# A change to a kernel

A Trainium2 kernel in raw Bass. Each change is traced through the code before it is run; then its result is given, and at the end why.

## The inputs

From the reference program:

~~~python
D_MODEL = 1024
BATCH = 1
SEQ = 128
DEPTH = 2
DEC_BATCH = 1
DEC_SEQ = 512
PAST_LEN = 128
GRID_W = 64
ROPE_THETA = 10000.0
EPS = 1e-6
Q_BLOCK = 128
N_BRANCH = 4
BRANCH_W = D_MODEL // 4
GDN_HEADS = 4
GDN_DK = BRANCH_W // GDN_HEADS
GDN_DV = BRANCH_W // GDN_HEADS
GDN_CHUNK = 64
CONV_K = 5
DIFF_HEADS = 4
DIFF_DV = BRANCH_W // DIFF_HEADS
DIFF_DQK = DIFF_DV // 2
SGU_GROUPS = 4
SGU_DIM = BRANCH_W // SGU_GROUPS
SPATIAL_CHUNK = 128
GQA_HEADS = 4
GQA_KV_HEADS = 2
GQA_DH = BRANCH_W // GQA_HEADS
N_GROUPS = 4
EXPERTS_PER_GROUP = 4
N_EXPERTS = N_GROUPS * EXPERTS_PER_GROUP
TOP_K_INNER = 2
D_EXPERT = D_MODEL // 4
IN_COLS = sum(IN_WIDTHS)
kernel_name = 'hybrid_diffusion_prefix_trunk'
~~~

The reference program's inputs, by name, type and shape:

~~~text
x_prompt: float32 [1, 128, 1024]
x_sample: float32 [1, 512, 1024]
state_gdn: float32 [1, 2, 2, 4, 64, 64]
cache_diff_k: float32 [1, 2, 128, 4, 64]
cache_diff_v: float32 [1, 2, 128, 4, 64]
cache_gqa_k: float32 [1, 2, 128, 2, 64]
cache_gqa_v: float32 [1, 2, 128, 2, 64]
c: float32 [1, 1024]
c_ctx: float32 [1024]
ada_w: float32 [2, 1024, 6144]
ada_b: float32 [2, 6144]
norm1: float32 [2, 1024]
norm2: float32 [2, 1024]
w_in: float32 [2, 1024, 6928]
gdn_conv: float32 [2, 5, 768]
gdn_a_log: float32 [2, 2, 4]
gdn_dt_bias: float32 [2, 2, 4]
gdn_norm: float32 [2, 64]
diff_lambda: float32 [2, 4, 32]
diff_norm: float32 [2, 64]
sgu_norm: float32 [2, 256]
sgu_ws: float32 [2, 4, 128, 128]
sgu_b: float32 [2, 4, 128]
gqa_qnorm: float32 [2, 64]
gqa_knorm: float32 [2, 64]
w_branch: float32 [2, 4, 256, 1024]
w_out: float32 [2, 1024, 1024]
moe_wg: float32 [2, 1024, 4]
moe_bg: float32 [2, 4]
moe_we: float32 [2, 1024, 16]
moe_be: float32 [2, 16]
moe_w1: float32 [2, 16, 1024, 256]
moe_w3: float32 [2, 16, 1024, 256]
moe_w2: float32 [2, 16, 256, 1024]
final_norm: float32 [1024]
~~~

## The kernel

This version passes the check below. Parts that the changes do not touch are left out, as marked.

~~~python
import math
from contextlib import ExitStack
import numpy as np
import concourse.bass as bass
from concourse import mybir
F32 = mybir.dt.float32
I32 = mybir.dt.int32
ALU = mybir.AluOpType
ACT = mybir.ActivationFunctionType
AX = mybir.AxisListType
P = 128
D = 1024
KD = D // P
DEPTH = 2
CTX, LAT = 128, 512
T = CTX + LAT
NT = T // P
EPS = 1e-6
GRID_W = 64
H = 4
DK = 64
# ... lines 22 to 26 left out
TOK_COLS = 2064
GATE_COL = QKV_COLS + TOK_COLS
C_GATE, C_AB, C_QB, C_KB, C_VB, C_U, C_V, C_QD, C_KD, C_VD = 0, 256, 272, 528, 784, 1040, 1296, 1552, 1808, 1936
NE, NG, EPG, FE = 16, 4, 4, 256
HS = 64
HU = 36
# ... lines 33 to 47 left out
    parts, at, where = [], 0, {}
# ... lines 49 to 74 left out
        ar, ac = row[:, None] * inv[None, :], col[:, None] * inv[None, :]
# ... lines 76 to 79 left out
    put("first", np.tile(4.0 - np.arange(4), (P, 1)))
# ... lines 81 to 94 left out
PTOK = MODB + 4 * D
MERGED = PTOK
OT = PTOK + NT * D
QPRE = PTOK + NT * TOK_COLS
OALL = QPRE + NQKV * CONV_IN
RING = OALL + NT * D
RING_WORDS = 12288
TMP = RING + RING_WORDS
ARENA = max(TMP + 2048, NS * 6144 + 6400)
class Own:
    def __init__(self, eng, sem):
        self.eng, self.sem, self.n = eng, sem, {}
    def tell(self, ins, sem):
        self.n[sem.name] = self.n.get(sem.name, 0) + 1
        ins.then_inc(sem, 1)
        self.eng.wait_ge(sem, self.n[sem.name])
    def link(self, ins):
        self.tell(ins, self.sem)
    def send(self, ins, sem):
        self.n[sem.name] = self.n.get(sem.name, 0) + 1
        ins.then_inc(sem, 1)
    def settle(self, sem):
        self.eng.wait_ge(sem, self.n[sem.name])
def build(nc, a, outs, where):
    ctx = ExitStack()
    ds = bass.ds
    with ctx:
# ... lines 122 to 128 left out
        slots = sb("slots", [P, NT * 2], I32)
        slot_cols = sb("slot_cols", [P, MT, 1], I32)
        slot_ids = slot_cols[:, :, :].rearrange("p j o -> p (j o)")
        wrow = sb("wrow", [P, HU + 1, 1], I32)
        slot_col = sb("slot_col", [P, NT * 2, 1], I32)
        psum = ctx.enter_context(nc.psum_tensor("psum", [P, 8, 512], F32))
        mod_rows = nc.dram_tensor("mod_rows", [DEPTH, 2, 6 * D], F32).ap()
# ... lines 136 to 138 left out
        decay_dram = nc.dram_tensor("decay_rows", [2 * H, LAT], F32).ap()
# ... lines 140 to 143 left out
        def ar(at, *shape):
            n = int(np.prod(shape))
            v = arena[:, at:at + n]
            if len(shape) == 2:
                v = v.rearrange("p (a b) -> p a b", b=shape[1])
            elif len(shape) == 3:
                v = v.rearrange("p (a b c) -> p a b c", b=shape[1], c=shape[2])
            return v
        def sm(at, *shape):
            n = int(np.prod(shape))
            v = small[:, at:at + n]
            if len(shape) == 2:
                v = v.rearrange("p (a b) -> p a b", b=shape[1])
            elif len(shape) == 3:
                v = v.rearrange("p (a b c) -> p a b c", b=shape[1], c=shape[2])
            return v
        def bank(i, n=1):
            return psum[:, i:i + n, :].rearrange("p a b -> p (a b)")
# ... lines 162 to 181 left out
        def bc(v, shape, axis):
            return v.unsqueeze(axis).broadcast_to([P, *shape])
        eps_col = sm(0, 1)
# ... lines 185 to 191 left out
        def load_ada_rows(eng, layer, i0, n, bias, norm, gain, sem):
            for c in range(4):
                q = slice(CT * c, CT * (c + 1))
                src = a["ada_b"][ds(layer, 1), i0 * D:(i0 + n) * D].rearrange("a (i c j) -> c (a i) j", i=n, c=4)[c]
                eng.dma_start(bias[q, :, :], src.partition_broadcast(CT)).then_inc(sem, 16)
                if norm:
                    src = a[norm][ds(layer, 1), :].rearrange("a (c j) -> c (a j)", c=4)[c]
                    eng.dma_start(gain[q, :], src.partition_broadcast(CT)).then_inc(sem, 16)
        def load_ada_half(sp, layer, i, kh, slot, sem):
            src = a["ada_w"][ds(layer, 1), kh * 512:(kh + 1) * 512, i * D:(i + 1) * D]
            sp.dma_start(slot, src.rearrange("a (k p) n -> p (a k) n", p=P)).then_inc(sem, 16)
# ... lines 203 to 216 left out
        def store_ada(sp, layer, i0, n, src, sem):
            dst = mod_rows[ds(layer, 1), :, i0 * D:(i0 + n) * D].rearrange("a s (i c j) -> s c (a i) j", i=n, c=4)
            for st in range(2):
                sp.dma_start(dst[st], src[st:P:CT, :, :]).then_inc(sem, 16)
# ... lines 221 to 226 left out
        def copy_cols(own, b, done):
            for i in range(2):
                src = psum[:, b, 2 * i * P:2 * (i + 1) * P].rearrange("p (w c s) -> p s c w", w=2, c=4)[:, 0:2]
                own.send(nc.vector.tensor_copy(mcol[:, 2 * i:2 * i + 2, :].rearrange("p s (c w) -> p s c w", c=4), src), done)
        def row_of(layer, st, at):
            return mod_rows[ds(layer, 1), st, at:at + D].rearrange("a n -> (a n)").partition_broadcast(P)
        N_NAMES = ("h_out gate_w w0 w1 w2 own_a own_v std xm nt_ps nt_done proj_ps evac_a evac_v aw rows_in mod_ps "
                   "row_done stored_mod ")
        X_NAMES = "f1 st0 st1 xt_ps xt_done h_ps sig hdn ht_ps ht_done y_ps y_v g2 fused "
        PN = sems("first", N_NAMES + "ctx_in lat_in ident_in consts_in cond_loaded sig cond_ready aw0 aw1 aw2 aw3 rows0_in mod0_ps row0_done "
                           "cols_ps cols")
        XN = sems("next", N_NAMES + X_NAMES)
        W = {n: ctx.enter_context(nc.semaphore(n)) for n in "gl_ps gl_done gw0 gw1 gs0 gs1 gs2".split()}
        XF = sems("last", X_NAMES + "gain own_a own_v std done out")
        G = sems("gdn", "conv_in tiny_in own_a own_v own_p conv sig silu sq ssq sqrt qkn tr_ps tr_done ab_abs "
# ... lines 242 to 252 stand in the diff
        ptok = ar(PTOK, NT, TOK_COLS)
        qpre = ar(QPRE, NQKV, CONV_IN)
        slotN = ada_slot(OALL)
        rowsN, biasN, gainN = ar(OALL + 4096, 3, 256), ar(MODB, 3, 256), ar(TMP + 2048, 256)
# ... lines 257 to 260 left out
        for n, (at, w) in enumerate(chunks):
# ... lines 262 to 269 left out
        HT = T // 2
# ... lines 271 to 284 left out
        def load_later_chunks(sp, S, layer):
# ... lines 286 to 296 left out
            sp.wait_ge(S["xm"], NT)
# ... lines 298 to 304 left out
        def evacuate(i, copy):
            n, kind, x0, x1, x2 = items[i]
            src = psum[:, 4 + i % 4, :]
# ... lines 308 to 312 left out
        def turn_tile(pe, S, t):
            pe.wait_ge(S["xm"], t + 1)
# ... lines 315 to 320 left out
        def project_all(pe, S, turned):
            def project(i, k0, k1):
                n, kind, x0, x1, x2 = items[i]
                first = i == 0 or items[i - 1][0] != n
# ... lines 325 to 371 left out
            own.tell(nc.vector.tensor_scalar(xm2[:, t % 2, :], h[:, t, :], rstd[:, t:t + 1], None, ALU.mult), S["xm"])
# ... lines 373 to 388 left out
        with nc.Block() as block:
            @block.sync
            def _(sp):
                sp.dma_start(ar(0, KD), a["c_ctx"].rearrange("(k p) -> p k", p=P),
                             allow_slow_non_contiguous=True).then_inc(PN["cond_loaded"], 16)
                sp.dma_start(ar(KD, KD), a["c"][0].rearrange("(k p) -> p k", p=P),
                             allow_slow_non_contiguous=True).then_inc(PN["cond_loaded"], 16)
# ... lines 396 to 463 left out
        def move_gates(sp, l, items):
            for i in items:
# ... lines 466 to 470 left out
                half = (part % 2) * HT
# ... lines 472 to 476 left out
        def gate_filler(pe, l, first):
            issued = [first]
            def fill(n):
                for _ in range(min(n, GITEMS * KD - issued[0])):
# ... lines 481 to 487 left out
                    f, half = (part // 2) * P, (part % 2) * HT
# ... lines 489 to 506 left out
        for l in range(DEPTH):
            qkv = ar(MODB, NQKV, CONV_OUT)
            o_all = ar(OALL, NT, D)
# ... lines 510 to 554 left out
            def half(x, s, which):
# ... lines 556 to 581 left out
            with nc.Block() as block:
                @block.sync
                def _(sp):
                    clear(sp, "first" if l == 0 else "next")
                    clear(sp, "gathers")
                    for k in range(CONV):
                        sp.dma_start(convw[:, k, :], a["gdn_conv"][ds(l, 1), k, :].rearrange("a (c p) -> p (a c)", p=P),
                                     allow_slow_non_contiguous=True).then_inc(G["conv_in"], 16)
# ... lines 590 to 791 left out
                def _(act):
# ... lines 793 to 803 left out
                    for c in range(4):
# ... lines 805 to 809 left out
                        own.tell(nc.scalar.activation(sig[:, c % 2, :], bank(2 * (c % 2), 2)[:, 0:CONV_OUT], ACT.Sqrt,
                                                      bias=eps64_col if c < 2 else eps_col,
                                                      scale=float(DK) if c < 2 else 1.0), G["sqrt"])
# ... lines 813 to 831 left out
                    def load_decays(step):
                        act.wait_ge(G["grow_out"], 16)
                        act.wait_ge(G["mm"], 2 * step)
                        for d, t in enumerate(tiles_of(step)):
                            rows = decay_dram[H * d:H * (d + 1), (t - 1) * P:t * P]
# ... lines 837 to 875 left out
                def _(v):
# ... lines 877 to 944 left out
                    for d in range(2):
                        for q in range(BW - 1):
                            r, rows = later(d, q)
# ... lines 948 to 1013 left out
                def _(g):
# ... lines 1015 to 1024 left out
                    g.wait_ge(G["tr_done"], NT)
# ... lines 1026 to 1059 left out
            vcb, vcd = ar(g0 + 5376, 256), ar(g0 + 5632, 128)
            kcb, kcd = ar(g0 + 5760, 256), ar(g0 + 6016, 128)
            E2 = [ar(g0 + 6144, 2, 640), ar(TMP, 2, 640)]
            PT = [ar(g0 + 7424, 5, P), ar(TMP + 1280, 5, P)]
            ws = ar(g0 + 8064, H, P)
            wsT = ar(g0 + 8576, H, P)
            vn = ar(g0 + 9088, NT, 256)
            qdn = ar(g0 + 10368, NT, 384)
            rt1 = ar(MODB, NT, 512)
            rt2 = ar(MODB + 2560, 512)
# ... lines 1070 to 1076 stand in the diff
            lsum, neglam = sm(664, 2), sm(666, 1)
            qss = sm(668, NT * 6)
            vss = sm(700, NT)
            bT = sm(706, H)
            mx, lsm, rl = sm(712, 2), sm(766, 2, 2), sm(740, 2, 4)
# ... lines 1082 to 1087 stand in the diff
            units = [(t, j, u) for t in range(NT) for j in HEADS for u in range(2 if j < H else 1)]
            att_items = [(t, j) for t in range(NT) for j in HEADS]
            NI = len(att_items)
            DIFF_DONE = att_items.index((NT - 1, H - 1)) + 1
            units_of = [[n for n, x in enumerate(units) if x[:2] == item] for item in att_items]
# ... lines 1093 to 1095 left out
            def load_branch(sp, i):
# ... lines 1097 to 1099 left out
                src = a["w_branch"][ds(l, 1), n, :, c * 512:(c + 1) * 512]
                if n < H - 1:
                    sp.dma_start(wbr[i % 4], src.rearrange("a (k p) n -> p (a k) n", p=P)).then_inc(wM[i % 4], 16)
                else:
                    for kv in range(2):
                        sp.dma_start(wbr[i % 4][kv * DK:(kv + 1) * DK], src[:, kv * P:(kv + 1) * P, :]
# ... lines 1106 to 1122 stand in the diff
                    sp.dma_start(bT, a["sgu_b"][ds(l, 1)].rearrange("a g p -> p (a g)"),
                                 allow_slow_non_contiguous=True).then_inc(B["in_b"], 16)
                    sp.dma_start(ws, a["sgu_ws"][ds(l, 1)].rearrange("a g p q -> p (a g) q")).then_inc(B["in_ws"], 16)
                    for dst, src in ((kcb, a["cache_diff_k"]), (vcb, a["cache_diff_v"]), (kcd, a["cache_gqa_k"]),
                                     (vcd, a["cache_gqa_v"])):
                        sp.dma_start(dst, src[0, ds(l, 1)].rearrange("a s h d -> (a s) (h d)")).then_inc(B["in_ws"], 16)
                    for dst, src in ((outs["dk"], ptok[:, 0, C_KB:C_KB + 256]), (outs["dv"], ptok[:, 0, C_VB:C_VB + 256]),
                                     (outs["gv"], ptok[:, 0, C_VD:C_VD + 128])):
                        sp.dma_start(dst[0, ds(l, 1)].rearrange("a s h d -> (a s) (h d)"), src).then_inc(B["ctx_out"], 16)
# ... lines 1132 to 1140 left out
                def _(pe):
# ... lines 1142 to 1147 left out
                    ins.then_inc(B["wt_ps"], 1)
                    fill(ATT_HEAD[1])
                    pe.wait_ge(B["wt_done"], 1)
                    pe.wait_ge(B["vn"], 1)
                    for g in range(H):
                        if g >= 2:
                            pe.wait_ge(B["z_done"], g - 1)
                        nc.tensor.matmul(psum[:, 2 + g % 2, 0:NT * DK], wsT[:, g, :],
                                         vn[:, :, g * DK:(g + 1) * DK], start=True, stop=True).then_inc(B["z_ps"], 1)
                    for i, t in enumerate((0, None, 1, 2, 3, 4)):
# ... lines 1158 to 1160 left out
                        if i >= 1:
                            pe.wait_ge(B["tr_done"], i)
# ... lines 1163 to 1175 left out
                    pe.wait_ge(B["tr_done"], 6)
                    pe.wait_ge(B["z_done"], H)
                    def scores(i):
# ... lines 1179 to 1183 left out
                        nk = P if units[pair[0]][0] == 0 else 5 * P
                        for k0 in range(0, nk, 512):
                            k1 = min(k0 + 512, nk)
                            for n in pair:
# ... lines 1188 to 1195 left out
                                ins = nc.tensor.matmul(bank(2 * (n % 2), 2)[:, k0:k1], qk[base:base + w, chunk, qcol:qcol + P],
                                                       qk[base:base + w, kchunk, kcol + k0:kcol + k1], start=True, stop=True)
                                if k1 == nk:
                                    ins.then_inc(B["sc_ps"], 1)
                    def turn_p(i):
                        t, j = att_items[i]
                        pe.wait_ge(B["comb"], i + 1)
# ... lines 1203 to 1208 stand in the diff
                    def values(i):
                        t, j = att_items[i]
                        nkt = 1 if t == 0 else 5
                        pe.wait_ge(B["pt_done"], i + 1)
                        if i:
                            pe.wait_ge(B["o_done"], outs_of(i))
# ... lines 1215 to 1229 stand in the diff
                        if i + 1 < NI:
# ... lines 1231 to 1238 stand in the diff
                    fill(GITEMS * KD)
                @block.scalar
                def _(act):
                    own = Own(act, B["own_a"])
                    evac = gate_evacuator(act, own, l, GDN_ITEMS)
                    own.tell(nc.scalar.activation(osq, o_all[:, :, 0:256], ACT.Square), B["osq"])
                    evac(GDN_FILL // KD)
                    act.wait_ge(B["oreduced"], 1)
                    own.tell(nc.scalar.activation(oss, oss, ACT.Sqrt, bias=eps_col, scale=1.0 / DK), B["ostd"])
# ... lines 1248 to 1254 left out
                    act.wait_ge(B["wt_ps"], 1)
# ... lines 1256 to 1271 left out
                    act.wait_ge(B["lam_e"], 1)
                    own.tell(nc.scalar.activation(lsum, lsum, ACT.Exp), B["lam"])
                    evac(ATT_PRE // KD)
                    def exps(i):
                        for u, n in enumerate(units_of[i]):
                            nk = P if units[n][0] == 0 else 5 * P
                            act.wait_ge(B["mx"], n + 1)
                            if i >= 2:
                                act.wait_ge(B["pt_ps"], i - 1)
                                act.wait_ge(B["rl"], i - 1)
                            own.send(nc.scalar.activation(E2[i % 2][:, u, 0:nk], bank(2 * (n % 2), 2)[:, 0:nk], ACT.Exp,
                                                          bias=mx[:, n % 2:n % 2 + 1], accum_out=lsm[:, i % 2, u:u + 1]),
                                     B["e"])
                    exps(0)
                    for i, (t, j) in enumerate(att_items):
                        nk = P if t == 0 else 5 * P
                        if i + 1 < len(att_items):
                            exps(i + 1)
# ... lines 1290 to 1301 stand in the diff
                    own = Own(v, B["own_v"])
                    vec = nc.vector
                    v.wait_ge(B["osq"], 1)
                    own.tell(vec.tensor_reduce(oss, osq.rearrange("p t (h d) -> p (t h) d", h=H), AX.X, ALU.add), B["oreduced"])
                    v.wait_ge(B["sq"], 1)
                    own.tell(vec.tensor_reduce(qss, rt1[:, :, 0:384].rearrange("p t (h d) -> p t h d", h=6), AX.X, ALU.add),
                             B["rstd_in"])
                    own.link(vec.tensor_tensor(vn, ptok[:, :, C_V:C_V + 256], ptok[:, :, C_V:C_V + 256], ALU.mult))
# ... lines 1310 to 1316 stand in the diff
                        xq = ptok[:, t, C_QD:C_QD + 256].rearrange("p (a c d) -> p a c d", a=2, c=2)
                        oq_ = qdn[:, t, 0:256].rearrange("p (c a d) -> p a c d", a=2, c=2)
                        own.link(vec.tensor_tensor(oq_, xq, qg.unsqueeze(1).unsqueeze(1).broadcast_to([P, 2, 2, DK]),
                                                   ALU.mult))
                        own.tell(vec.tensor_tensor(qdn[:, t, 256:384].rearrange("p (h d) -> p h d", h=2), x[:, 4:6, :],
                                                   bc(kg, [2, DK], 1), ALU.mult), B["qd_ready"])
# ... lines 1323 to 1334 left out
                    own.tell(vec.tensor_reduce(lsum, lprod, AX.X, ALU.add), B["lam_e"])
                    for g in range(H):
                        v.wait_ge(B["z_ps"], g + 1)
                        own.tell(vec.scalar_tensor_tensor(
                            o_all[:, :, 512 + g * DK:512 + (g + 1) * DK],
                            psum[:, 2 + g % 2, 0:NT * DK].rearrange("p (t d) -> p t d", t=NT), bT[:, g:g + 1],
                            ptok[:, :, C_U + g * DK:C_U + (g + 1) * DK], ALU.add, ALU.mult), B["z_done"])
# ... lines 1342 to 1348 stand in the diff
                            v.wait_ge(B["sc_ps"], n + 1)
                            if n >= 2:
                                v.wait_ge(B["e"], n - 1)
                            own.send(vec.tensor_reduce(mx[:, n % 2:n % 2 + 1], bank(2 * (n % 2), 2)[:, 0:nk], AX.X,
                                                       ALU.max, negate=True), B["mx"])
                    def combine(i):
                        t, j = att_items[i]
                        nk = P if t == 0 else 5 * P
                        v.wait_ge(B["e"], units_of[i][-1] + 1)
                        if i >= 2:
                            v.wait_ge(B["o_done"], outs_of(i - 1))
                        r, sums, E_ = rl[:, i % 2, :], lsm[:, i % 2, :], E2[i % 2]
                        if j < H:
# ... lines 1362 to 1418 stand in the diff
                    gt = nc.gpsimd.tensor_tensor
                    own.tell(gt(rt1[:, :, 0:384], ptok[:, :, C_QD:C_QD + 384], ptok[:, :, C_QD:C_QD + 384], ALU.mult), B["sq"])
                    g.wait_ge(B["rstd_in"], 1)
                    for t in range(1, NT):
                        for heads, d, x, co, si in ((16, 32, ptok[:, t, C_QB:C_QB + 512], cb, sb_),
# ... lines 1424 to 1444 left out
            oT = ar(OT, KD, T)
# ... lines 1446 to 1472 left out
            sel1, sel2, assign = sm(360, NT, 16), sm(440, NT, 16), sm(520, NT + 1, 16)
# ... lines 1474 to 1505 left out
            def load_up(u, parts=(0, 1)):
                at = HU if u == 0 and l + 1 == DEPTH else unit_of(u)
                for i in parts:
                    rows = (w1r, w3r)[i]
# ... lines 1510 to 1531 left out
            def merge_sync(sp):
# ... lines 1533 to 1541 left out
                def load_out(half):
                    src = a["w_out"][ds(l, 1), half * 512:(half + 1) * 512, :]
# ... lines 1544 to 1549 left out
                def load_first_expert():
                    sp.wait_ge(M["out_ps"], 2 * NT)
                    for i, name in enumerate(("moe_w1", "moe_w3")):
                        sp.dma_start(wup[0][:, i * 2048:(i + 1) * 2048].rearrange("p (k n) -> p k n", k=KD),
                                     a[name][ds(l, 1), 0, :, :].rearrange("a (p k) n -> p (a k) n", p=P))\
                          .then_inc(M["early"], 16)
                def store_tokens(t):
                    sp.wait_ge(M["xm"], t + 1)
                    sp.dma_start(tok_rows[t * P:(t + 1) * P, :], xm5[:, t, :]).then_inc(M["stored"], 16)
# ... lines 1559 to 1572 left out
                sp.wait_ge(M["tr_done"], NT)
# ... lines 1574 to 1578 left out
                sp.dma_start(lrow, a["layer_consts"][ds(l, 1), :, 2:3].rearrange("a p c -> p (a c)"),
                             allow_slow_non_contiguous=True).then_inc(M["w_in"], 16)
                sp.dma_start(wge[:, :, 0:4], a["moe_wg"][ds(l, 1)].rearrange("a (k p) n -> p (a k) n", p=P)).then_inc(M["w_in"], 16)
                sp.dma_start(wge[:, :, 4:20], a["moe_we"][ds(l, 1)].rearrange("a (k p) n -> p (a k) n", p=P)).then_inc(M["w_in"], 16)
                sp.dma_start(bge[:, 0:4], a["moe_bg"][ds(l, 1)].rearrange("a n -> (a n)").partition_broadcast(P)).then_inc(M["w_in"], 16)
                sp.dma_start(bge[:, 4:20], a["moe_be"][ds(l, 1)].rearrange("a n -> (a n)").partition_broadcast(P)).then_inc(M["w_in"], 16)
                for dst, at in ((scale_f, 4 * D), (shift_f, 3 * D)):
                    for st in range(2):
                        src = mod_rows[ds(l, 1), st, at:at + D].rearrange("a (k p) -> p (a k)", p=P)
                        sp.dma_start(dst[:, st, :], src, allow_slow_non_contiguous=True).then_inc(M["w_in"], 16)
# ... lines 1589 to 1613 left out
                sp.wait_ge(M["stored"], 16 * NT)
            def experts_sync(sp):
# ... lines 1616 to 1626 left out
                if last:
                    for t in range(NT):
                        sp.wait_ge(X["done"], t + 1)
                        dst = outs["y_prompt"][0] if t == 0 else outs["y_sample"][0, (t - 1) * P:t * P, :]
                        sp.dma_start(dst, fout[:, t, :]).then_inc(X["out"], 16)
# ... lines 1632 to 1635 left out
                    load_chunk(sp, X, l + 1, 2)
                    sp.wait_ge(X["fused"], NT)
                    load_later_chunks(sp, X, l + 1)
            def merge_tensor(pe):
# ... lines 1640 to 1647 stand in the diff
                    n, c, f, half = gparts[i]
# ... lines 1649 to 1656 stand in the diff
                        ins = nc.tensor.matmul(psum[:, 4 + i % 4, 0:HT], wbr[slot][:, k, f * P:(f + 1) * P],
                                               oT[:, 2 * n + k, half * HT:(half + 1) * HT], start=(k == 0), stop=(k == 1))
                    ins.then_inc(M["up_ps"], 1)
                def output(i):
# ... lines 1661 to 1663 left out
                    for k in range(KD):
                        if i == 0 and k % 4 == 0:
                            pe.wait_ge(M["sum"], len(gparts) - 4 * PARTS if k == 0 else len(gparts))
# ... lines 1667 to 1669 left out
                def turn_h(t):
                    pe.wait_ge(M["h_new"], 2 * t + 2)
                    if t >= 1:
                        pe.wait_ge(M["ht_done"], t)
# ... lines 1674 to 1676 left out
                def logits(t):
                    pe.wait_ge(M["ht_done"], t + 1)
# ... lines 1679 to 1682 left out
                    ins.then_inc(M["lg_ps"], 1)
# ... lines 1684 to 1694 left out
                pe.wait_ge(M["tr_done"], NT)
# ... lines 1696 to 1713 left out
                pe.wait_ge(M["assign"], 1)
                totals = psum[:, 0, 0:(NT + 1) * 16]
                nc.tensor.matmul(totals, c_("before"), assign.rearrange("p t e -> p (t e)"), start=True, stop=False)
# ... lines 1717 to 1720 left out
                ins.then_inc(M["rank_ps"], 1)
# ... lines 1722 to 1724 left out
                pe.wait_ge(M["one_hot"], 1)
# ... lines 1726 to 1730 left out
                ins.then_inc(M["map_ps"], 1)
# ... lines 1732 to 1735 left out
            def experts_tensor(pe):
# ... lines 1737 to 1744 left out
                def up(j):
# ... lines 1746 to 1749 left out
                    if j >= 2:
                        pe.wait_ge(X["ht_done"], j - 1)
# ... lines 1752 to 1764 left out
                def down(j):
                    pe.wait_ge(X["ht_done"], j + 1)
# ... lines 1767 to 1789 left out
                        turn_hidden(j)
                if not last:
                    project_all(pe, X, 0)
            def merge_scalar(act):
# ... lines 1794 to 1802 stand in the diff
                    act.wait_ge(lM[j % 3], 16 * (j // 3 + 1))
                    if i >= 2:
                        act.wait_ge(M["prod"], i - 1)
                    own.send(nc.scalar.activation(sg[:, i % 2, :], lgt[j % 3][:, f, half * HT:(half + 1) * HT],
                                                  ACT.Sigmoid), M["sig"])
                act.wait_ge(M["up_ps"], len(gparts))
                for t in range(NT):
                    act.wait_ge(M["h_new"], 2 * t + 2)
                    own.link(nc.scalar.activation(junk2, h[:, t, :], ACT.Square, accum_out=ss[:, t:t + 1]))
                    own.tell(nc.scalar.activation(rstd[:, t:t + 1], ss[:, t:t + 1], ACT.Sqrt, bias=eps_col,
                                                  scale=1.0 / D), M["std"])
                    if t < NT - 1:
                        act.wait_ge(M["ht_ps"], t + 1)
                        if t >= 2:
                            act.wait_ge(M["lg_ps"], t - 1)
                        own.tell(nc.scalar.activation(hT2[t % 2].rearrange("p k t -> p (k t)"), bank(2, 2), ACT.Copy),
                                 M["ht_done"])
                act.wait_ge(M["e_in"], 1)
                own.tell(nc.scalar.activation(m4, m4, ACT.Exp), M["e_out"])
                act.wait_ge(M["e2_in"], 1)
                own.tell(nc.scalar.activation(ee, ee, ACT.Exp), M["e2_out"])
            def experts_scalar(act):
                def evac_x(j):
# ... lines 1826 to 1828 left out
                    nc.scalar.activation(xgT[:, j % 2, :], bank(0, 2), ACT.Copy).then_inc(X["xt_done"], 1)
# ... lines 1830 to 1833 left out
                for j in range(MT + 1):
# ... lines 1835 to 1843 left out
                    if j < MT:
# ... lines 1845 to 1847 left out
                        nc.scalar.activation(hT, psum[:, 2 + j % 2, 0:256], ACT.Copy)\
                            .then_inc(X["ht_done"], 1)
# ... lines 1850 to 1882 left out
                        copy_turned(act, own, X, t - 1)
                    copy_turned(act, own, X, NT - 1)
                    copy_even(act, own, X)
# ... lines 1886 to 1893 stand in the diff
                    if i >= 2:
                        v.wait_ge(M["sum"], i - 1)
                    own.send(vec.tensor_tensor(pr[:, i % 2, 0:HT], sg[:, i % 2, :], psum[:, 4 + i % 4, 0:HT],
                                               ALU.mult), M["prod"])
                link(vec.memset(assign[:, NT, :], 0.0))
                v.wait_ge(M["g1"], 32)
                v.wait_ge(M["h_in"], 16)
                v.wait_ge(M["sum"], len(gparts))
# ... lines 1902 to 1927 left out
                v.wait_ge(M["lg_ps"], NT - 1)
# ... lines 1929 to 1933 left out
                own.tell(vec.tensor_copy(hT2[(NT - 1) % 2].rearrange("p k t -> p (k t)"), bank(2, 2)), M["ht_done"])
                scale_rows(NT - 1)
                v.wait_ge(M["lg_ps"], NT)
                scaled_logits(NT - 1)
                first = bc(c_("first"), [NT, 4], 1)
# ... lines 1939 to 1949 left out
                own.tell(vec.tensor_tensor(m4, gl, bc(gmax, [NT, 4], 2), ALU.subtract), M["e_in"])
# ... lines 1951 to 1957 left out
                own.tell(vec.tensor_tensor(assign[:, 0:NT, :], sel1, sel2, ALU.add), M["assign"])
                own.tell(vec.tensor_tensor(ee, v2, v1, ALU.subtract), M["e2_in"])
                shift_rows(NT - 1)
                v.wait_ge(M["e_out"], 1)
                link(vec.tensor_reduce(gsum, m4, AX.X, ALU.add))
                v.wait_ge(M["rank_ps"], 1)
# ... lines 1964 to 1978 left out
                own.tell(vec.tensor_copy(wrow[:, 0:HU, 0], texp), M["wrow"])
# ... lines 1980 to 2000 left out
                    own.tell(vec.tensor_copy(wrow[:, HU:, 0], first_up), M["wrow"])
# ... lines 2002 to 2008 left out
                own.tell(vec.tensor_copy(slot_ids, psum[:, 1, 0:MT]), M["slots"])
# ... lines 2010 to 2070 left out
            def merge_gpsimd(g):
                own = Own(g, M["own_p"])
                for i, (n, c, f, half) in enumerate(gparts):
                    g.wait_ge(M["prod"], i + 1)
                    dst = mT[:, 4 * c + f, half * HT:(half + 1) * HT]
                    if n == 0:
                        own.send(nc.gpsimd.tensor_copy(dst, pr[:, i % 2, 0:HT]), M["sum"])
                    else:
                        g.wait_ge(M["sum"], i - PARTS + 1)
                        own.send(nc.gpsimd.tensor_tensor(dst, dst, pr[:, i % 2, 0:HT], ALU.add), M["sum"])
# ... lines 2081 to 2165 left out
def kernel(**inputs):
# ... lines 2167 to 2172 left out
    given.update(consts=table, layer_consts=layer, ids=ids)
# ... lines 2174 to 2176 left out
    outs = {name: nc.dram_tensor(f"out_{name}", shape, F32, kind="ExternalOutput").ap() for name, shape in _OUTS}
# ... lines 2178 to 2180 left out
~~~

## The check

Each version is built for the chip and then run in the instruction-level simulator with its race detector on. The run must end, and the outputs must be finite and agree with the reference within bounds. A version can fail by a data race, a semaphore race, a deadlock, NaN or inf, wrong values, a read of memory that it has not written, or a refusal by the build. The simulator fills memory that was never written with NaN and refuses most reads of bytes that still belong to an earlier tile.

## Change 1, to the kernel above

~~~diff
--- before.py
+++ after.py
@@ -242,11 +242,11 @@
                         "ab_exp la gcol_ps gcols gexps g_ps kk_ps kq_ps gsub dt bt mm bs t_ps t_done u_ps x_new xt_half xt_new "
                         "xt0 x0_ps x0 g16_ps kk16_ps kk16 e16_in e16_out d16 lb_ps x16 picks ksqs_ps r_new y_ps y_done my_ps o_done kd st_ps s_new s_in s_out zero osig gt_ps gt_done grow_out dec_in")
         B = sems("att", "in_b in_ws osq oreduced ostd own_a own_v own_p sq rstd_in rstd qd_ready roped tr_ps tr_done ctx_out sc_ps "
-                        "qstd mx e comb rl pt_ps pt_done o_ps o_done wt_ps wt_done vn z_ps z_done lam_e lam ssd sstd "
+                        "qstd mx e comb rl pt_ps pt_done o_ps o_done wt_ps wt_done vn z_ps z_done sqr head_ps head_in lam_e lam ssd sstd "
                         "vss")
         M = sems("merge", "lg0 lg1 lg2 h_in wo g1 wa0 wa1 wa2 wa3 own_a own_v own_p tr_ps tr_done sig up_ps prod sum "
                           "out_ps gprod w_in scaled modb aw0 aw1 aw2 aw3 rows_in mod_ps row_done stored_mod cols_ps cols h_new std ht_ps "
-                          "ht_done lg_ps gqa_in early xm stored e_in e_out e2_in e2_out assign rank_ps wrow one_hot map_ps slots")
+                          "ht_done lg_ps turned_in early xm stored e_in e_out e2_in e2_out assign rank_ps wrow one_hot map_ps slots")
         modb = ar(MODB, 4, D)
         xt = ar(XT, KD, T)
         xm2 = ar(TMP, 2, D)
@@ -1070,7 +1070,7 @@
             cb, sb_ = (c_(f"{x}_b").rearrange("p (t d) -> p t d", d=32) for x in ("cos", "sin"))
             cd, sd = (c_(f"{x}_d").rearrange("p (t d) -> p t d", d=64) for x in ("cos", "sin"))
             qg, kg = sm(20, DK), sm(84, DK)
-            dng, sgn = sm(148, DK), sm(212, 256)
+            sgn = sm(212, 256)
             lamp = sm(468, 4, 32)
             lamc = sm(596, 2)
             lprod = sm(600, 2, 32)
@@ -1082,6 +1082,7 @@
             dss = sm(720, NT * H)
             SC_B = 32 ** -0.5
             osq, oss, gng = ar(QPRE, NT, 256), ar(QPRE + 1280, NT * H), ar(QPRE + 1300, DK)
+            by_head, squares, dcol = ar(QPRE + 1364, P), ar(QPRE + 1492, P), ar(QPRE + 1620, 1)
             ATT_HEAD = (3 * KD, 3 * KD, 3, 7)
             ATT_PRE = GDN_FILL + ATT_HEAD[0] + ATT_HEAD[1] + 5 * ATT_HEAD[2] + ATT_HEAD[3]
             HEADS = (0, 1, 2, 3, 4, 6, 5, 7)
@@ -1106,17 +1107,20 @@
                                      .rearrange("a (k d) n -> d (a k) n", d=DK)).then_inc(wM[i % 4], 16)
             scored_with = [[n, n + 1] if n % 2 == 0 else [] for n in (us[0] for us in units_of)]
             item_fill = [0 if i >= NI else 3 if att_items[i][0] == 0 else 4 for i in range(NI + 1)]
-            o_ps = psum[:, 5, P:P + DK]
             o2_ps = psum[:, 5, 2 * P:3 * P]
-            closes = [j < H or n % 2 == 1 for n, (t, j) in enumerate(att_items)]
-            outs_of = lambda n: sum(closes[:n])
+            head_ps = psum[:, 5, 3 * P:4 * P]
+            sums_at = [i + 2 for i, (t, j) in enumerate(att_items) if j in (1, 3)]
+            outs_of = lambda n: n // 2
             with nc.Block() as block:
                 @block.sync
                 def _(sp):
                     clear(sp, "gdn")
-                    for dst, src in ((qg, a["gqa_qnorm"]), (kg, a["gqa_knorm"]), (dng, a["diff_norm"]), (sgn, a["sgu_norm"]),
+                    for dst, src in ((qg, a["gqa_qnorm"]), (kg, a["gqa_knorm"]), (sgn, a["sgu_norm"]),
                                      (gng, a["gdn_norm"])):
                         sp.dma_start(dst, src[ds(l, 1)].rearrange("a d -> (a d)").partition_broadcast(P)).then_inc(B["in_b"], 16)
+                    for half in range(2):
+                        sp.dma_start(dcol[half * DK:(half + 1) * DK, :], a["diff_norm"][ds(l, 1)].rearrange("a d -> d a"),
+                                     allow_slow_non_contiguous=True).then_inc(B["in_b"], 16)
                     sp.dma_start(sm(468, 128), a["diff_lambda"][ds(l, 1)].rearrange("a i d -> (a i d)")
                                  .partition_broadcast(P)).then_inc(B["in_b"], 16)
                     sp.dma_start(lamc, a["layer_consts"][ds(l, 1), :, 0:2].rearrange("a p c -> p (a c)")).then_inc(B["in_b"], 16)
@@ -1203,6 +1207,8 @@
                         if i:
                             pe.wait_ge(B["pt_done"], i)
                             pe.wait_ge(B["o_done"], outs_of(i))
+                        if i in sums_at:
+                            pe.wait_ge(B["head_in"], sums_at.index(i) + 1)
                         for k in range(1 if t == 0 else 5):
                             ins = tr(bank(4, 2)[:, k * P:(k + 1) * P], E2[i % 2][:, 0, k * P:(k + 1) * P], ident)
                         ins.then_inc(B["pt_ps"], 1)
@@ -1215,15 +1221,18 @@
                         for k in range(nkt):
                             start, stop = k == 0, k == nkt - 1
                             if j < H:
-                                val = (vcb if t and k == 0 else ptok[:, k, C_VB:C_VB + 256])[:, j * DK:(j + 1) * DK]
-                                ins = nc.tensor.matmul(o_ps, PT[i % 2][:, k, :], val, start=start, stop=stop)
+                                val = (vcb if t and k == 0 else ptok[:, k, C_VB:C_VB + 256])[:, (j - 1) * DK:(j + 1) * DK]
                             else:
                                 val = vcd if t and k == 0 else ptok[:, k, C_VD:C_VD + 128]
-                                for kv in range(2):
-                                    rows = slice(kv * DK, (kv + 1) * DK)
-                                    ins = nc.tensor.matmul(o2_ps[rows, :], val[:, rows], PT[(i - 1 + kv) % 2][:, k, :],
-                                                           start=start, stop=stop)
+                            for first in range(2):
+                                rows = slice(first * DK, (first + 1) * DK)
+                                ins = nc.tensor.matmul(o2_ps[rows, :], val[:, rows], PT[(i - 1 + first) % 2][:, k, :],
+                                                       start=start, stop=stop)
                         ins.then_inc(B["o_ps"], 1)
+                    def head_sums(n):
+                        pe.wait_ge(B["sqr"], n + 1)
+                        pe.wait_ge(B["pt_done"], sums_at[n])
+                        nc.tensor.matmul(head_ps, by_head, squares, start=True, stop=True).then_inc(B["head_ps"], 1)
                     scores(0)
                     fill(ATT_HEAD[3])
                     for i in range(NI + 1):
@@ -1231,8 +1240,10 @@
                             scores(i + 1)
                         ahead = 2 if i and i + 1 < NI and not scored_with[i + 1] else 0
                         fill(ahead)
-                        if i and closes[i - 1]:
+                        if i and i % 2 == 0:
                             values(i - 1)
+                        if i in sums_at:
+                            head_sums(sums_at.index(i))
                         fill(item_fill[i] - ahead)
                         if i < NI:
                             turn_p(i)
@@ -1290,12 +1301,12 @@
                         evac((ATT_PRE + sum(item_fill[:i])) // KD)
                         act.wait_ge(B["pt_ps"], i + 1)
                         if i >= 2:
-                            act.wait_ge(B["o_ps"], outs_of(i - 1 if closes[i - 2] else i))
+                            act.wait_ge(B["o_ps"], outs_of(i))
                         own.send(nc.scalar.activation(PT[i % 2][:, 0:nk // P, :].rearrange("p a b -> p (a b)"),
                                                       bank(4, 2)[:, 0:nk], ACT.Copy), B["pt_done"])
-                        if i == DIFF_DONE + 1:
+                        if i == DIFF_DONE + 2:
                             act.wait_ge(B["ssd"], 1)
-                            own.tell(nc.scalar.activation(dss, dss, ACT.Sqrt, bias=eps_col, scale=1.0 / DK), B["sstd"])
+                            own.tell(nc.scalar.activation(vn, vn, ACT.Sqrt, bias=eps_col, scale=1.0 / DK), B["sstd"])
                     evac(GITEMS)
                 @block.vector
                 def _(v):
@@ -1310,7 +1321,7 @@
                     own.tell(vec.tensor_reduce(vss, vn, AX.X, ALU.add), B["vss"])
                     v.wait_ge(B["qstd"], 1)
                     own.link(vec.reciprocal(qss, qss))
-                    v.wait_ge(B["in_b"], 16 * 8)
+                    v.wait_ge(B["in_b"], 16 * 9)
                     def scale_qd(t):
                         x = ptok[:, t, C_QD:C_QD + 384].rearrange("p (h d) -> p h d", h=6)
                         own.link(vec.tensor_tensor(x, x, bc(qss[:, t * 6:(t + 1) * 6], [6, DK], 2), ALU.mult))
@@ -1342,7 +1353,11 @@
                     v.wait_ge(B["lam"], 1)
                     own.link(vec.tensor_tensor(neglam, lsum[:, 1:2], lsum[:, 0:1], ALU.subtract))
                     own.link(vec.tensor_tensor(neglam, neglam, lamc[:, 0:1], ALU.subtract))
-                    own.link(vec.tensor_scalar(dng, dng, lamc[:, 1:2], None, ALU.mult))
+                    own.link(vec.tensor_tensor(dcol, dcol, lamc[:, 1:2], ALU.mult))
+                    own.link(vec.memset(by_head, 0.0))
+                    for half in range(2):
+                        rows = slice(half * DK, (half + 1) * DK)
+                        own.link(vec.memset(by_head[rows, rows], 1.0))
                     def maxima(i):
                         for n in units_of[i]:
                             nk = P if units[n][0] == 0 else 5 * P
@@ -1362,57 +1377,51 @@
                             own.link(vec.reciprocal(r[:, 0:2], sums))
                             own.tell(vec.scalar_tensor_tensor(r[:, 2:3], sums[:, 0:1], r[:, 1:2], neglam,
                                                               ALU.mult, ALU.mult), B["rl"])
-                            own.send(vec.scalar_tensor_tensor(E_[:, 0, 0:nk], E_[:, 1, 0:nk], r[:, 2:3], E_[:, 0, 0:nk],
-                                                              ALU.mult, ALU.add), B["comb"])
+                            own.link(vec.scalar_tensor_tensor(E_[:, 0, 0:nk], E_[:, 1, 0:nk], r[:, 2:3], E_[:, 0, 0:nk],
+                                                              ALU.mult, ALU.add))
                         else:
                             own.tell(vec.reciprocal(r[:, 0:1], sums[:, 0:1]), B["rl"])
-                            own.send(vec.tensor_scalar(E_[:, 0, 0:nk], E_[:, 0, 0:nk], r[:, 0:1], None, ALU.mult), B["comb"])
+                        own.send(vec.tensor_scalar(E_[:, 0, 0:nk], E_[:, 0, 0:nk], r[:, 0:1], None, ALU.mult), B["comb"])
                     def outputs(i):
                         t, j = att_items[i]
                         v.wait_ge(B["o_ps"], outs_of(i + 1))
+                        at = 256 + P * (j // 2) if j < H else 768 + P * HEADS[H::2].index(j - 2)
+                        own.tell(vec.tensor_copy(o_all[:, t, at:at + P], o2_ps), B["o_done"])
                         if j < H:
-                            at = 256 + j * DK
-                            own.send(vec.tensor_scalar(o_all[:, t, at:at + DK], o_ps, rl[:, i % 2, 0:1],
-                                                       None, ALU.mult), B["o_done"])
-                        else:
-                            at = 768 + P * HEADS[H::2].index(j - 2)
-                            own.send(vec.tensor_copy(o_all[:, t, at:at + P], o2_ps), B["o_done"])
+                            n = sums_at.index(i + 2)
+                            if n:
+                                v.wait_ge(B["head_ps"], n)
+                            own.send(vec.tensor_tensor(squares, o_all[:, t, at:at + P], o_all[:, t, at:at + P], ALU.mult),
+                                     B["sqr"])
+                    def take_sums(n):
+                        v.wait_ge(B["head_ps"], n + 1)
+                        own.tell(vec.tensor_copy(vn[:, n // 2, (n % 2) * P:(n % 2 + 1) * P], head_ps), B["head_in"])
                     def normalize_a(t):
                         x = o_all[:, t, 0:256]
                         hd = x.rearrange("p (h d) -> p h d", h=H)
                         own.link(vec.tensor_tensor(hd, hd, bc(oss[:, t * H:(t + 1) * H], [H, DK], 2), ALU.mult))
                         own.link(vec.tensor_tensor(hd, hd, bc(gng, [H, DK], 1), ALU.mult))
                         own.link(vec.tensor_tensor(x, x, ptok[:, t, C_GATE:C_GATE + 256], ALU.mult))
-                    def square_b():
-                        own.settle(B["o_done"])
-                        own.link(vec.tensor_tensor(vn, o_all[:, :, 256:512], o_all[:, :, 256:512], ALU.mult))
-                        own.tell(vec.tensor_reduce(dss, vn.rearrange("p t (h d) -> p (t h) d", h=H), AX.X, ALU.add), B["ssd"])
-                    def normalize_b(t):
-                        x = o_all[:, t, 256:512].rearrange("p (h d) -> p h d", h=H)
-                        own.link(vec.tensor_tensor(x, x, bc(dss[:, t * H:(t + 1) * H], [H, DK], 2), ALU.mult))
-                        own.link(vec.tensor_tensor(x, x, bc(dng, [H, DK], 1), ALU.mult))
                     v.wait_ge(B["ostd"], 1)
                     own.link(vec.reciprocal(oss, oss))
                     maxima(0)
                     for i in range(NI + 1):
                         if i + 1 < NI:
                             maxima(i + 1)
+                        if i in sums_at:
+                            take_sums(sums_at.index(i))
                         if i < NI:
                             combine(i)
-                        if i and closes[i - 1]:
+                        if i and i % 2 == 0:
                             outputs(i - 1)
                         if i % 4 == 2 and 10 <= i < 10 + 4 * NT:
                             normalize_a((i - 10) // 4)
-                        if i == DIFF_DONE:
-                            square_b()
-                        if i == DIFF_DONE + 2:
-                            v.wait_ge(B["sstd"], 1)
-                            own.link(vec.reciprocal(dss, dss))
-                            normalize_b(0)
-                            normalize_b(1)
-                        if i == DIFF_DONE + 3:
-                            for t in range(2, NT):
-                                normalize_b(t)
+                        if i == sums_at[-1]:
+                            own.tell(vec.memset(rl[:, 0, 3:4], 0.0), B["ssd"])
+                    v.wait_ge(B["sstd"], 1)
+                    own.link(vec.reciprocal(vn, vn))
+                    own.link(vec.scalar_tensor_tensor(o_all[:, :, 256:512], o_all[:, :, 256:512], dcol, vn,
+                                                      ALU.mult, ALU.mult))
                 @block.gpsimd
                 def _(g):
                     own = Own(g, B["own_p"])
@@ -1640,8 +1649,8 @@
                 def turn(t):
                     if t >= 2:
                         pe.wait_ge(M["tr_done"], t - 1)
-                    for k in range(KD - 2):
-                        ins = nc.tensor.transpose(bank(2 * (t % 2), 2)[:, k * P:(k + 1) * P],
+                    for n, k in enumerate((0, 1, 4, 5)):
+                        ins = nc.tensor.transpose(psum[:, t % 2, n * P:(n + 1) * P],
                                                   o_all[:, t, k * P:(k + 1) * P], ident)
                     ins.then_inc(M["tr_ps"], 1)
                 def branch_up(i):
@@ -1649,8 +1658,8 @@
                     slot = (i // PARTS) % 4
                     if i % PARTS == 0:
                         pe.wait_ge(wM[slot], (32 if n == H - 1 else 16) * (i // PARTS // 4 + 1))
-                        if n == H - 1:
-                            pe.wait_ge(M["gqa_in"], 1)
+                        if n % 2 == 1:
+                            pe.wait_ge(M["turned_in"], n // 2 + 1)
                     if i >= 4:
                         pe.wait_ge(M["prod"], i - 3)
                     for k in range(2):
@@ -1794,9 +1803,9 @@
                 own = Own(act, M["own_a"])
                 for t in range(NT):
                     act.wait_ge(M["tr_ps"], t + 1)
-                    own.tell(nc.scalar.activation(oT[:, 0:KD - 2, t * P:(t + 1) * P],
-                                                  bank(2 * (t % 2), 2)[:, 0:(KD - 2) * P]
-                                                  .rearrange("p (k t) -> p k t", k=KD - 2), ACT.Copy), M["tr_done"])
+                    own.tell(nc.scalar.activation(oT.rearrange("p (b k) t -> p b k t", b=H)[:, 0::2, :, t * P:(t + 1) * P],
+                                                  psum[:, t % 2, :].rearrange("p (b k t) -> p b k t", b=2, k=2), ACT.Copy),
+                             M["tr_done"])
                 own.link(nc.scalar.activation(ss[:, 0:1], eps_col, ACT.Sigmoid))
                 for i, (n, c, f, half) in enumerate(gparts):
                     j = i // PARTS
@@ -1886,8 +1895,10 @@
             def merge_vector(v):
                 own = Own(v, M["own_v"])
                 vec, link = nc.vector, own.link
-                own.send(vec.tensor_copy(oT[:, KD - 2:, :].rearrange("p k (t q) -> p t k q", t=NT),
-                                         o_all[:, :, 768:].rearrange("p t (k q) -> p t k q", k=2)), M["gqa_in"])
+                for n in (1, 3):
+                    own.send(vec.tensor_copy(oT[:, 2 * n:2 * n + 2, :].rearrange("p k (t q) -> p t k q", t=NT),
+                                             o_all[:, :, 256 * n:256 * (n + 1)].rearrange("p t (k q) -> p t k q", k=2)),
+                             M["turned_in"])
                 for i in range(len(gparts)):
                     v.wait_ge(M["sig"], i + 1)
                     v.wait_ge(M["up_ps"], i + 1)
~~~

### Trace

1. The diff, hunk by hunk.
 - Semaphores: `B` gains `sqr head_ps head_in`; `M` renames `gqa_in` to `turned_in`.
 - `dng` goes; `by_head`, `squares`, `dcol` are placed at QPRE+1364, +1492, +1620.
 - `o_ps` goes; `head_ps` is bank 5 columns 384..511; `sums_at`, `outs_of = n // 2`.
 - sync: two `dcol` loads replace the `dng` load.
 - tensor: `turn_p` waits `head_in`; `values` runs once per item pair into `o2_ps`; `head_sums` is new.
 - scalar: the `o_ps` wait changes; Sqrt now covers `vn`, at DIFF_DONE+2.
 - vector: in_b count 9, `dcol` scaling, `by_head` memsets, the scale in `combine`, `outputs`, `take_sums`, final normalization.
 - merge: four transposes per tile in one bank; DVE copies branches 1 and 3 to `oT`.

2. Indices. `HEADS` is (0,1,2,3,4,6,5,7), so an item index is 8t+position and NI = 40. Differential items with j in (1,3) sit at 8t+1 and 8t+3, so `sums_at` = 3,5,11,13,...,35,37: ten entries. DIFF_DONE = index of (4,3) + 1 = 36. `outputs(i-1)` runs at even i≥2, handling odd items 1,3,...,39. For j<H those are 8t+1 and 8t+3, and i+2 is in the list, so `sums_at.index` succeeds.

3. in_b count. Before: 5 vectors + diff_lambda + lamc + bT = 8. Now: 4 + 2 + 1 + 1 + 1 = 9, matching `16 * 9`. The `dcol` destination `[64,1]` and source `[1,64]` rearranged to `d a`, `[64,1]`, agree in shape. The full count also covers `dcol` before its DVE scaling.

4. Does the QPRE scratch overlap something live? `gng` ends at QPRE+1364, where `by_head` begins; 1364+128 = 1492, 1492+128 = 1620. The QPRE region runs NQKV*CONV_IN words up to OALL, over 1621 if CONV_IN exceeds T and NQKV is 6. Part of the `g0` layout is in unprinted lines. `osq` and `gng` already use the front of this region in the same phase, and `gng` is loaded in the same block; the neighbours' exact placement cannot be read.

5. Values. For item 1, heads 0 and 1: `val` spans (j-1)*64 to (j+1)*64 = 0..127. `first`=0 uses `PT[(i-1)%2]` = PT[0], head 0, rows 0..63; `first`=1 uses PT[1], head 1. The output is transposed: rows = head dims, columns = tokens. Accumulation per half lies in partitions 0..63 and 64..127, separate quadrants. The PSUM page confines a `first_mm` clear to the quadrants written, so interleaving the groups is safe. GQA did likewise before.
 In GQA pairs, `HEADS` order (4,6),(5,7) has j=6 and 7 at odd slots: unchanged.

6. `values(i-1)` at even i, before `turn_p(i)`, waits `pt_done` ≥ i, so both PT slots are filled. Its `o_done` wait, `outs_of(i-1)` = (i-1)//2: for i=4, item 3, one; output 0 has been copied. Good. Scalar at item i≥2 overwrites PT[i%2] after `o_ps` ≥ i//2: item 2 needs 1 (values(1), issued at loop i=2 before `turn_p(2)`); item 3 also 1, covering PT[1] of item 1. Closed.

7. `head_ps` shares bank 5 with `o2_ps` and with bank(4,2) columns 512..639, the fifth P tile. Bank × quadrant exclusivity must therefore be checked. At loop i=3 (in `sums_at`), PE order: `scores(4)`, `head_sums(0)`, fill, `turn_p(3)`. `head_sums(0)` waits `sqr` ≥ 1 and `pt_done` ≥ 3, so scalar's read of item 2's transposes has ended. `sqr` follows `o_done`, so the o2 read is done. `turn_p(3)` then waits `head_in` ≥ 1 before writing bank 5 again. DVE's `take_sums` reads bank 5 meanwhile; the other PE traffic is `fill`, whose banks are in omitted lines but predate this. Scalar's copy of item 3 follows `turn_p(3)`. No overlap.
 In the o2 case: `values(1)` at loop 2, then `turn_p(2)` waits `o_done` ≥ outs_of(2) = 1, hence after DVE's read. For odd i, say 3, the wait is 1, with no values between. Closed.
 Does the transposes' clearing of bank bits hurt? Every group in `o2_ps` and `head_ps` restarts with `start`, and none straddles a `turn_p`.

8. Deadlock question. DVE loop i=2: `maxima(3)`, `combine(2)`, `outputs(1)`. `outputs(1)` needs `o_ps` ≥ 1 from PE loop 2, which needs `pt_done` 2. `turn_p(2)` needs `comb` 3 (done before outputs) and `o_done` 1. Fine. DVE loop 3: `maxima(4)` needs scores(4), issued first in PE loop 3; `take_sums(0)` needs `head_ps` 1, needs `pt_done` 3, which follows `turn_p(2)` in PE loop 2. Then `combine(3)`; `turn_p(3)` needs `comb` 4 and `head_in` 1. Fine.
 `combine(i)` waits `o_done` ≥ outs_of(i-1): i=2 gives 0, i=3 gives 1, i=4 gives 1; each is produced at DVE loop 2 at latest. That wait once guarded `rl` reuse; `rl` is now read only by DVE's own `combine`. E2[0] rewritten by exps(i) waits `pt_ps` and `rl` ≥ i-1, both unchanged. `exps(i+1)` for i+1=3 needs `pt_ps` 2: fine.

9. Can the added `tensor_scalar` race? The preceding write is now `link`ed, so it waits; `r[:,0:1]` is reciprocal 1/l0, linked. The combination (E0 + E1·r2)·r0, with r2 = l0·(1/l1)·neglam, gives E0/l0 + neglam·E1/l1. Correct.

10. `squares`: written in `outputs`, after `o_done` was told (own wait, so `o_all` is visible). Before overwriting for n≥1, the wait is `head_ps` ≥ n, covering the previous matmul. For `outputs(3)` at loop 4, head_sums(0) was at loop 3. For n=2, `outputs(9)` at loop 10, `head_ps` 2 from loop 5. Good. `by_head` reaches PE through `sqr`, issued later on DVE after linked waits. Its products sum 64 partitions per head and broadcast them; both operands are fp32 `[128,128]`.
 memset on `by_head[64:128, 64:128]` starts at a quadrant: legal.

11. `vn` reuse: earlier vn holds the SGU operand for z matmuls, read by PE before `z_ps`; DVE waited all `z_ps` before `maxima(0)`. `take_sums(n)` fills `vn[:, n//2, half]`, matching `at` 256 + P*(j//2): n%2 = 0 for j=1, and 1 for j=3. Ten fills cover [5,256]. After the tenth at i=37, `ssd` is told by a memset to rl[:,0,3:4], a column `rl` has (4 wide). The memset follows linked `take_sums`, and the Sqrt on `vn` waits `ssd`.
 Scalar's Sqrt at i = 38 (DIFF_DONE+2) follows item 38's copy, which needs `turn_p(38)`; DVE reaches i=37 end independently. `outs_of(38)`=19: values(37) at loop 38. Meanwhile DVE `outputs(37)` needs only PE. exps(39) was sent earlier at scalar loop 38. No cycle. Sqrt scale 1/64 gives the root mean square.

12. Final op: `scalar_tensor_tensor(o, o, dcol, vn, mult, mult)`; `dcol` is `[P,1]`, rows half*64+d, matching transposed layout rows. All on SBUF, three-dimensional `[P,5,256]`; reciprocal linked first; o_all writes from `outputs` were told. `dcol` scaled by `lamc[:,1:2]`. The `link` wait finishes it before the block ends.

13. Merge. `turn(t)` writes columns 0..511 of bank t%2; before t=2 it waits `tr_done` 1. Transposed chunks 0,1,4,5 (branches 0 and 2) go to oT b=0 and 2: `oT` viewed `p (b k) t`, `[:,0::2]` gives b 0,2, shapes [P,2,2,128]: agree. Rearrange of psum bank [P,512] to b2 k2 t128 agrees. Four free patterns including partition fit the 4-D operand.
 DVE copies n=1: o_all columns 256..511 to oT chunks 2,3; k is head pair, rows two heads by dim, matching the normal transposed ordering. n=3 covers chunks 6,7. `branch_up` waits `turned_in` 1 for branch 1, 2 for branch 3.
 Are two sends on one queue a hazard for these counts? DVE's are FIFO with increments at completion, so value 1 implies the first. Sends are not settled before `M["sum"]` work, but outputs are disjoint from `pr`.

14. OT = PTOK overlaps `ptok`; the block boundary precedes merge. Does `gng` or anything still read removed `dng`? The only printed users, in `normalize_b`, are removed. `square_b` is gone with its settle; the settle's role passes to `own.tell(..., o_done)`.

15. Weighing. No printed line yields a failure. The riskiest new access is `head_ps` in bank 5 amid transposes and `o2_ps`, closed by `pe.wait_ge(B["pt_done"], sums_at[n])` with the `head_in` wait in `turn_p`. Residual doubt lies in the unseen QPRE layout and fill banks. The forecast is a pass.

Verdict before the run: it passes the check (chance of passing: 79 in 100).

### Result

The version passed the check. It also gave the right result on a Trainium2 chip.

## Why change 1 passed

A near version failed with a data race:

~~~text
PsumBankConflict: PSUM bank conflict (core 0): PE WRITE(psum) and the earlier DVE READ(psum) both use PSUM bank 5, partitions 0-31, and nothing orders them: the earlier instruction is DVE instruction #463 and engine PE is only synchronized with DVE instructions through #462.
Prior Instruction I-5538 : DVE TensorCopy wait:S[b32]>=1 out=[dt.float32@arena_set+37632:[[43264, 128], [1, 128]]] in=[dt.float32@psum_set+2944:[[4096, 128], [1, 128]]]  update:S[b33]++1
[cut]
~~~

From that version to this one:

~~~diff
--- before.py
+++ after.py
@@ -1208,4 +1208,6 @@
                             pe.wait_ge(B["pt_done"], i)
                             pe.wait_ge(B["o_done"], outs_of(i))
+                        if i in sums_at:
+                            pe.wait_ge(B["head_in"], sums_at.index(i) + 1)
                         for k in range(1 if t == 0 else 5):
                             ins = tr(bank(4, 2)[:, k * P:(k + 1) * P], E2[i % 2][:, 0, k * P:(k + 1) * P], ident)
@@ -1230,6 +1232,5 @@
                     def head_sums(n):
                         pe.wait_ge(B["sqr"], n + 1)
-                        if n:
-                            pe.wait_ge(B["head_in"], n)
+                        pe.wait_ge(B["pt_done"], sums_at[n])
                         nc.tensor.matmul(head_ps, by_head, squares, start=True, stop=True).then_inc(B["head_ps"], 1)
                     scores(0)
@@ -1408,10 +1409,10 @@
                         if i + 1 < NI:
                             maxima(i + 1)
+                        if i in sums_at:
+                            take_sums(sums_at.index(i))
                         if i < NI:
                             combine(i)
                         if i and i % 2 == 0:
                             outputs(i - 1)
-                        if i in sums_at:
-                            take_sums(sums_at.index(i))
                         if i % 4 == 2 and 10 <= i < 10 + 4 * NT:
                             normalize_a((i - 10) // 4)
~~~

The tightest place is PSUM bank 5. It holds `head_ps`, `o2_ps` and the fifth transpose of `bank(4, 2)`. DVE reads `head_ps` in `take_sums`, and PE must not write the bank during that read. In this version `turn_p` contains `pe.wait_ge(B["head_in"], sums_at.index(i) + 1)`, and `take_sums` runs before `combine(i)`.

The near version's message names a DVE TensorCopy from psum_set+2944. Since 5·512 + 384 = 2944, this is `head_ps`, and its wait of 1 makes it `take_sums(0)` at i = 3. There `take_sums` followed `combine(3)`. PE's `comb` wait therefore reached only through #462, likely the last instruction of `combine(3)`, and the copy is #463.

The printed part of the message does not name the PE write. It is likely `values(3)` writing `o2_ps`: item 3 has t = 0, so `turn_p(3)` makes one transpose, into bank 4. Now `turn_p(3)` waits for the copy, and `values(3)` follows on PE. The moved call also puts the copy, with its own wait, before `comb`. Either line alone appears enough against this conflict (not run). The third difference, the `pt_done` wait in `head_sums`, guards another access: scalar's read of the fifth transpose, for items with t ≥ 1.

The rule is in the Trainium skill's PSUM page and the message: different engines' accesses to one bank and quadrant need an order.

The trace in hindsight. Step 7 decided it: `head_sums`, the `head_in` wait and `turn_p` were put in order on bank 5.

Step 7 is false in "then waits `head_in` ≥ 1 before writing bank 5 again": item 3 has t = 0, so `turn_p(3)` writes bank 4 only, and the next printed bank 5 write is `values(3)`. The wait still precedes that write on PE.

Step 14 is false in "OT = PTOK": the code has `OT = PTOK + NT * D`, 5120 words further, and `MERGED = PTOK`. The overlap with `ptok` remains. Step 14 is also false in "The only printed users, in `normalize_b`": `dng` was also loaded in sync and scaled by `lamc[:, 1:2]` on DVE; the diff replaces both, so no printed use remains.

Steps 4 and 7 rested on left-out lines for the QPRE neighbours and the banks of `fill`; the pass shows no conflict there in the runs made.

To carry over. When a new PSUM result shares a bank with other PE outputs, check that the reader's copy is ordered before PE's next write anywhere in that bank and quadrant. A wait on an earlier instruction of the reader's engine does not cover a copy issued after it.
